# A change to a kernel

A Trainium2 kernel in Tile. Each change is traced through the code before it is run; then its result is given, and at the end why.

## The inputs

From the reference program:

~~~python
D_MODEL = 1024
BATCH = 1
SEQ = 256
DEPTH = 1
DEC_BATCH = 1
DEC_SEQ = 32
PAST_LEN = 256
CHUNK = 64
A_HEADS = 4
A_HEAD_DIM = 256
A_WIDTH = A_HEADS * A_HEAD_DIM
B_HEADS = 8
B_HEAD_DIM = 128
B_WIDTH = B_HEADS * B_HEAD_DIM
IDX_HEADS = 8
IDX_DIM = 64
TOPK_MAX = 256
Q_BLOCK = 16
N_BUCKETS = 32
MAX_DISTANCE = 128
LN_EPS = 1e-5
HEAD_NORM_EPS = 1e-6
DN_ALPHA = (2 * DEPTH) ** 0.25
DN_BETA = (8 * DEPTH) ** -0.25
COL_SIZES = (A_WIDTH, A_WIDTH, A_WIDTH, A_WIDTH, A_WIDTH, A_HEADS, A_HEADS,
             B_WIDTH, B_WIDTH, B_WIDTH, B_WIDTH, IDX_HEADS * IDX_DIM, IDX_DIM, IDX_HEADS,
             D_MODEL, D_MODEL)
IN_COLS = sum(COL_SIZES)
kernel_name = 'hybrid_mlstm_dsa_stream_step'
_drawn_inputs = setup_inputs
def setup_inputs(seed: int = 0) -> dict:
    key = jax.random.key(seed)
    ks = jax.random.split(key, 20)
    nrm = lambda i, shape: jax.random.normal(ks[i], shape, jnp.float32)
    return {
        'x_prompt': nrm(0, (BATCH, SEQ, D_MODEL)),
        'x_sample': nrm(1, (DEC_BATCH, DEC_SEQ, D_MODEL)),
        'cache_k': nrm(2, (DEC_BATCH, PAST_LEN, B_HEADS, B_HEAD_DIM)),
        'cache_v': nrm(3, (DEC_BATCH, PAST_LEN, B_HEADS, B_HEAD_DIM)),
        'cache_idx_k': nrm(4, (DEC_BATCH, PAST_LEN, IDX_DIM)),
        'state_C': nrm(5, (DEC_BATCH, A_HEADS, A_HEAD_DIM, A_HEAD_DIM)) * 0.1,
        'state_n': nrm(6, (DEC_BATCH, A_HEADS, A_HEAD_DIM)) * 0.5,
        'state_m': nrm(7, (DEC_BATCH, A_HEADS)),
        'w_in': nrm(8, (D_MODEL, IN_COLS)) * (D_MODEL ** -0.5),
        'b_gates': jnp.concatenate([0.1 * nrm(9, (A_HEADS,)),
                                    jnp.linspace(3.0, 6.0, A_HEADS, dtype=jnp.float32) + 0.01 * nrm(10, (A_HEADS,))]),
        'a_norm_g': 1.0 + 0.01 * nrm(11, (A_WIDTH,)),
        'w_out_a': nrm(12, (A_WIDTH, D_MODEL)) * (A_WIDTH ** -0.5) * DN_BETA,
        'w_out_b': nrm(13, (B_WIDTH, D_MODEL)) * (B_WIDTH ** -0.5) * DN_BETA,
        'w_o': nrm(14, (D_MODEL, D_MODEL)) * (D_MODEL ** -0.5) * DN_BETA,
        'rel_bias': 0.2 * nrm(15, (N_BUCKETS, B_HEADS)),
        'ln_g': 1.0 + 0.01 * nrm(16, (D_MODEL,)),
        'ln_b': 0.01 * nrm(17, (D_MODEL,)),
    }
def setup_inputs(seed=0):
    import zlib
    import numpy as np
    out = dict(_drawn_inputs(seed))
    spreads = {}
    factors = {'cache_k': 4.35,
     'cache_v': 3.473,
     'cache_idx_k': 3.929,
     'a_norm_g': 8.0,
     'w_out_b': 2.891,
     'rel_bias': 8.0,
     'ln_g': 5.714,
     'ln_b': 5.743}
    for name, (base, spread) in spreads.items():
        noise = np.random.default_rng([zlib.crc32(name.encode()), seed]).standard_normal(out[name].shape)
        drawn = base * np.exp(spread * noise) if base else spread * noise
        out[name] = __import__('jax').numpy.asarray(drawn.astype(out[name].dtype))
    for name, factor in factors.items():
        out[name] = (out[name] * factor).astype(out[name].dtype)
    return out
~~~

## The kernel

This version passes the check below. Parts that the changes do not touch are left out, as marked.

~~~python
from collections import defaultdict
from contextlib import ExitStack
import numpy as np
import concourse.bass as bass
import concourse.tile as tile
from concourse import mybir
from concourse._compat import with_exitstack
F32 = mybir.dt.float32
F32R = mybir.dt.float32r
BF = mybir.dt.bfloat16
AF = mybir.ActivationFunctionType
OP = mybir.AluOpType
AX = mybir.AxisListType
PSUM = bass.MemoryType.PSUM
DRAM = bass.MemoryType.DRAM
D = 1024
TP = 256
TS = 32
T = TP + TS
KT = D // 128
AH, AD = 4, 256
BH, BD = 8, 128
IH, ID = 8, 64
CHUNK = 64
WARM = 20
FILL = 3
MID = 4
RAMP = 3
CALM = 8
PAST = 256
ALPHA = 2.0 ** 0.25
LN_EPS = 1e-5
HEAD_EPS = 1e-6
NREL = 576
REL0 = 287
MASK = -1e30
NOT_ADMISSIBLE = -3.0e38
TAKEN = -3.39e38
TAKEN_LIMIT = -3.2e38
SIZES = [("qa", 1024), ("ka", 1024), ("va", 1024), ("oa", 1024), ("za", 1024), ("ia", 4), ("fa", 4),
         ("qb", 1024), ("kb", 1024), ("vb", 1024), ("zb", 1024), ("qi", 512), ("ki", 64), ("wi", 8),
         ("ga", 1024), ("gb", 1024)]
START = {}
# ... lines 44 to 47 left out
def tile_order():
    order = [("sm", 0)] + [("qi", j) for j in range(4)]
    for h in range(BH):
        order += [("qb", h), ("kb", h), ("vb", h)]
    for h in range(AH):
        for n in ("qa", "ka", "va"):
            order += [(n, 2 * h), (n, 2 * h + 1)]
    order += [("zb", j) for j in range(8)]
    for h in range(AH):
        for j in (2 * h, 2 * h + 1):
            order += [("oa", j), ("za", j)]
    for j in range(8):
        order += [("gb", j), ("wb", j)]
    for j in range(8):
        order += [("ga", j), ("wa", j)]
    order += [("wo", j) for j in range(6)] + [("wn", 0), ("wn", 1)]
    return order
ORDER = tile_order()
NT = len(ORDER)
POS = {t: i for i, t in enumerate(ORDER)}
def ap_of(t, offset, dims):
    return bass.AP(tensor=t.tensor, offset=t.offset + offset, ap=dims)
@with_exitstack
def body(ctx, tc, a, o):
    nc = tc.nc
    pe, act, dve, pool, sp = nc.tensor, nc.scalar, nc.vector, nc.gpsimd, nc.sync
    P = ctx.enter_context(tc.tile_pool(name="keep", bufs=1))
    ps = ctx.enter_context(tc.tile_pool(name="ps", bufs=1, space=PSUM))
    dr = ctx.enter_context(tc.tile_pool(name="dr", bufs=1, space=DRAM))
    ctx.enter_context(tc.manual_schedule())
    def sb(name, shape, dt=F32, tag=None, bufs=1):
        return P.tile(shape, dt, name=name, tag=tag or name, bufs=bufs)
    def bank(name, n=512):
        return ps.tile([128, 512], F32, name=name, tag="side", bufs=6)
    jobs = defaultdict(list)
    procs = []
    def at(slot, fn, *args):
        jobs[slot].append((fn, args))
    def start(slot, gen):
        at(slot, procs.append, gen)
    store, lazy = {}, {}
    stage = {}
    split = {}
    high = set()
    loaded = set()
    def parts(t):
        n = (4, 2, 2)[t] if t < 3 else 1
        f = KT * 128 // n
        return [slice(c * f, (c + 1) * f) for c in range(n)]
    def load_tile(t):
        if t >= NT or t in loaded:
            return
        loaded.add(t)
        stage[t] = sb(f"wst{t}", [128, KT * 128], tag="wst", bufs=4)
        for s in parts(t):
            load_part(t, s)
    def load_part(t, s):
        sp.dma_start(stage[t][:, s], a["w"][:, t, s])
    def split_hi(t, part=None):
        if t >= NT or t in high:
            return
        load_tile(t)
        if t not in split:
            split[t] = (sb(f"wh{t}", [128, KT * 128], F32R, tag="wh", bufs=4),
                        sb(f"wl{t}", [128, KT * 128], F32R, tag="wl", bufs=4))
        for s in parts(t) if part is None else [part]:
            act.copy(split[t][0][:, s], stage[t][:, s])
        if part is None:
            high.add(t)
    def split_lo(t, part=None):
        if t >= NT:
            return
        wh, wl = split[t]
        for s in parts(t) if part is None else [part]:
            dve.tensor_tensor(wl[:, s], stage[t][:, s], wh[:, s].bitcast(F32), OP.subtract)
    xst = sb("xst", [128, KT, T], tag="a4")
    xh = sb("xh", [128, KT, T], F32R)
    xl = sb("xl", [128, KT, T], F32R)
    warm = sb("warm", [128, 256], BF)
    pool.memset(warm, 0.0)
    wp = bank("warm_p")
    def keep_warm(n):
        for _ in range(n):
            pe.matmul(wp[:, :256], lhsT=warm[:, :128], rhs=warm, start=True, stop=True)
    keep_warm(WARM)
    early = sb("early", [128, 2064], tag="v1l")
    sel = early[:4, 0:512].rearrange("p (h c) -> p h c", h=4)
    bms = early[:, 512:1088].rearrange("p (g t) -> p g t", g=2)
    kiT = early[:, 1088:1376]
    cki = early[:, 1376:1632]
    early2 = sb("early2", [128, 2 * NREL], tag="vaT")
    oneh = early2[:32, 0:NREL]
    rtab = early2[:8, NREL:]
    stage[0] = sb("wst0", [128, KT * 128], tag="wst", bufs=4)
    loaded.add(0)
    for c in range(4):
        s = slice(2 * c, 2 * c + 2)
        sp.dma_start(xst[:, s], a["x"][:, s])
        load_part(0, parts(0)[c])
    load_tile(1)
    relb = sb("relb", [32, 8])
    sp.dma_start(relb, a["rel_bias"])
    sp.dma_start(oneh, a["onehot"])
    cst = sb("cst", [128, 192])
    sp.dma_start(cst, a["cst"])
    ident, smask, stack = cst[:, 0:128], cst[:, 128:160], cst[:, 160:192]
    small = sb("small", [4, 3])
    sp.dma_start(small, a["small"])
    load_tile(2)
    sp.dma_start(sel, a["sel"])
    for c in range(2):
        sp.dma_start(cki[64 * c:64 * c + 64], a["cache_idx_k"])
    load_tile(3)
    ang = sb("ang", [128, 8])
    sp.dma_start(ang, a["a_norm_g"])
    for c in range(4):
        s = slice(2 * c, 2 * c + 2)
        act.copy(xh[:, s], xst[:, s])
        f = parts(0)[c]
        split_hi(0, f)
        split_lo(0, f)
        dve.tensor_tensor(xl[:, s], xst[:, s], xh[:, s].bitcast(F32), OP.subtract)
    split_hi(1)
    split_lo(1)
    def bias_table():
        r = rtab
        scr = dr.tile([8, 128, 384], F32, name="rscr")
        scs = dr.tile([8, TS, 320], F32, name="rscs")
        pa = bank("rb0")
        pe.matmul(pa[:8, :512], lhsT=relb, rhs=oneh[:, :512], start=True, stop=True)
        pb = bank("rb1")
        pe.matmul(pb[:8, :64], lhsT=relb, rhs=oneh[:, 512:], start=True, stop=True)
        act.copy(r[:, :512], pa[:8, :512])
        act.copy(r[:, 512:], pb[:8, :64])
        while cur[0] < 8:
            yield
        sp.dma_start(scr, r[:, None, REL0 - 255:REL0 + 129].to_broadcast([8, 128, 384]))
        sp.dma_start(scs, r[:, None, 0:320].to_broadcast([8, TS, 320]))
        yield
        yield
        bm = sb("bm", [128, 8, 384], tag="a5")
        store["bm"] = bm
        sp.dma_start(bm[:, :, 0:256], ap_of(scr, 127, [[383, 128], [128 * 384, 8], [1, 256]]))
        for i in range(4):
            sp.dma_start(bms[32 * i:32 * i + 32],
                         ap_of(scs, i * TS * 320 + 31, [[319, TS], [4 * TS * 320, 2], [1, T]]))
        yield
        pool.tensor_copy(bm[:, :, 256:384], bm[:, :, 128:256])
# ... lines 196 to 201 left out
    wms = sb("wms", [128, TS])
    ums = sb("ums", [4, TS])
    us = sb("us", [64, TP], F32R, tag="kw", bufs=2)
    sels = sb("sels", [64, 4, 128], F32R, tag="kw", bufs=2)
    def selectors():
        pool.memset(us.bitcast(F32), 0.0)
        pool.memset(sels.bitcast(F32), 0.0)
        for c in (0, 32):
            act.copy(sels[c:c + 4], sel)
    at(6, selectors)
    decb = sb("decb", [128, 4])
    qscale = sb("qscale", [128, 4, TS])
# ... lines 214 to 244 left out
    def gates():
        ig, z = store["ig"], store["z"]
        t = [store["gt"][:, 2 + i] for i in range(4)]
        ones = store["gt"][:, 6]
# ... lines 249 to 252 left out
        yield
        dve.tensor_scalar(t[0], t[1], 2.0, None, op0=OP.add)
        yield
        dve.reciprocal(t[0], t[0])
# ... lines 257 to 259 left out
        dve.tensor_mul(t[1], t[0], t[0])
        dve.tensor_scalar(t[2], t[1], 1.0 / 17.0, None, op0=OP.mult)
        for k in range(7, 0, -1):
            dve.scalar_tensor_tensor(t[2], t[2], 1.0 / (2 * k + 1), t[1], op0=OP.add, op1=OP.mult)
# ... lines 264 to 266 left out
        yield
        dve.tensor_scalar(t[0], z, 0.0, None, op0=OP.min)
        lf = t[1]
        dve.scalar_tensor_tensor(lf, t[2], -2.0, t[0], op0=OP.mult, op1=OP.add)
        yield
        b, m = t[0], t[2]
        dve.tensor_tensor_scan(b[:, :TP], ones[:, :TP], lf[:, :TP], 0.0, op0=OP.mult, op1=OP.add)
        dve.tensor_tensor_scan(b[:, TP:], ones[:, TP:], lf[:, TP:], 0.0, op0=OP.mult, op1=OP.add)
        yield
        dve.tensor_tensor_scan(m[:, :TP], lf[:, :TP], ig[:, :TP], 0.0, op0=OP.add, op1=OP.max)
# ... lines 277 to 279 left out
        dve.tensor_sub(u, b, m)
        dve.tensor_sub(g, ig, b)
        dve.tensor_scalar(ums, u[:, TP:], small[:, 2:3], None, op0=OP.add)
        m_out = sb("m_out", [4, 2])
        dve.tensor_copy(m_out[:, 0:1], m[:, TP - 1:TP])
        dve.tensor_copy(m_out[:, 1:2], m[:, T - 1:T])
        at(cur[0] + 3, lambda: sp.dma_start(o["m"], m_out))
        yield
        emn = sb("emn", [4, T], tag="sg", bufs=3)
        wst = sb("wsr", [4, T], tag="sg", bufs=3)
        act.activation(emn, m, AF.Exp, scale=-1.0)
        act.activation(wst[:, :TP], g[:, :TP], AF.Exp, bias=u[:, TP - 1:TP])
        act.activation(wst[:, TP:], g[:, TP:], AF.Exp, bias=u[:, T - 1:T])
        dec = sb("dec", [4, 1])
        act.activation(dec, ums[:, TS - 1:TS], AF.Exp)
        dg = sb("dg", [4, 4])
        dve.tensor_scalar(dg, ident[:4, :4], dec, None, op0=OP.mult)
        yield
        yield
        p = bank("gn_p")
        for q, src in enumerate((g, emn, wst)):
            for bl in range(2):
                c = (bl * 3 + q) * 4
                pe.transpose(p[:, c:c + 4], src[:, 128 * bl:128 * bl + 128], ident[:4, :4])
            c = (2 * 3 + q) * 4
            pe.transpose(p[:TS, c:c + 4], src[:, TP:T], ident[:4, :4])
        dve.tensor_copy(gnat, p[:, 0:24].rearrange("p (a b c) -> p a b c", a=2, b=3))
        for h in range(AH):
            dve.tensor_copy(gns[32 * h:32 * h + 32], p[:TS, 24 + h:36:4])
        yield
        pb = bank("dec_p")
        pe.matmul(pb[:, 0:4], lhsT=ones[:, :128], rhs=dg, start=True, stop=True)
        for h in range(AH):
            pe.matmul(pb[:, 4 + 32 * h:36 + 32 * h], lhsT=sel[:, h], rhs=ums, start=True, stop=True)
        dve.tensor_copy(decb, pb[:, 0:4])
        act.activation(qscale, pb[:, 4:132].rearrange("p (h t) -> p h t", h=4), AF.Exp)
        yield
        act.copy(us[0:4], u[:, :TP])
        dve.tensor_tensor(us[32:36], u[:, :TP], us[0:4].bitcast(F32), OP.subtract)
        w = bank("wsp")
        for h in range(AH):
            pe.matmul(w[32 * h:32 * h + 32, 0:TS], lhsT=sel[:, h, 0:TS], rhs=u[:, TP:T], start=True, stop=True)
        dve.tensor_tensor(wms, w[:, 0:TS], smask, OP.add)
        yield
        act.activation(wms, wms, AF.Exp, bias=gns[:, 0:1])
        for h in range(AH):
            w = bank(f"w{h}")
            pe.matmul(w[:, 0:256], lhsT=sels[:, h], rhs=us, start=True, stop=True)
            act.activation(wmat[:, h, 0:256], w[:, 0:256], AF.Exp, bias=gnat[:, 0, 0, h:h + 1])
            act.activation(wmat[:, h, 256:384], w[:, 128:256], AF.Exp, bias=gnat[:, 1, 0, h:h + 1])
# ... lines 330 to 332 left out
            yield
    qst = sb("qst", [128, IH, TP], F32R, tag="cv")
    qis = sb("qis", [128, 4, TS])
    kih = sb("kih", [128, TP], F32R, tag="hn", bufs=2)
    kil = sb("kil", [128, TP], F32R, tag="hn", bufs=2)
    def evac_qi(j, p):
        act.copy(qis[:, j], p[:, TP:T])
        half = (slice(0, 64), slice(64, 128))
        for e in range(2):
            act.copy(qst[half[e], 2 * j + e], p[half[e], :TP])
        for e in range(2):
            own, other, h = half[e], half[1 - e], 2 * j + e
            dve.tensor_tensor(qst[other, h], p[own, :TP], qst[own, h].bitcast(F32), OP.subtract)
    def index():
        acc = sb("acc", [128, 384], tag="sw", bufs=2)
        accs = sb("accs", [TS, T], tag="sw", bufs=2)
        srel = [sb(f"srel{i}", [128, T], tag="ba", bufs=2) for i in range(2)]
        for par in range(2):
            q = bank(f"ixs{par}")
            base = 64 * par
            for i in range(4):
                h = 2 * i + par
                lhs = qis[base:base + 64, i]
                pe.matmul(q[32 * i:32 * i + 32, 0:256], lhsT=lhs, rhs=cki[base:base + 64], start=True, stop=True)
                pe.matmul(q[32 * i:32 * i + 32, 256:T], lhsT=lhs, rhs=kiT[base:base + 64, TP:T], start=True, stop=True)
            dve.tensor_scalar(srel[par], q[:, :T], 0.0, ws[:, par:par + 1], op0=OP.max, op1=OP.mult)
# ... lines 359 to 386 left out
        for r in range(9):
            if r % 2:
                yield
            for i, (w, rows) in enumerate(((acc[:, 256:384], 128), (acc[:, 0:256], 128), (accs, TS))):
                if r == 8 and i < 2:
                    continue
# ... lines 393 to 395 left out
            yield
        bm = store["bm"]
        mk = sb("mk", [128, 384], tag="lg", bufs=3)
        mks = srel[0]
# ... lines 400 to 403 left out
        for h in range(0, 8, 2):
            dve.tensor_tensor(bm[:, h:h + 2], bm[:, h:h + 2], mk[:, None, :].to_broadcast([128, 2, 384]), OP.add)
            if h % 4 == 0:
                yield
        dve.tensor_tensor(bms, bms, mks[:, None, :].to_broadcast([128, 2, T]), OP.add)
        store["masked"] = True
    qbT = sb("qbT", [128, 8, T], tag="a1")
    kbT = sb("kbT", [128, 8, T], tag="a2")
    vn = sb("vn", [128, 3, D], tag="a6")
    cv = sb("cv", [128, 2, D], tag="cv")
    obT = qbT
    def load_cache_k():
        lazy["ckT"] = sb("ckT", [128, 8, PAST], tag="a4")
        sp.dma_start(lazy["ckT"], a["cache_k"])
    at(18, load_cache_k)
    at(22, lambda: sp.dma_start(cv, a["cache_v"]))
    scale = float(np.float32(BD ** -0.5))
    def vb_natural(h, vt):
        p = bank(f"vbn{h}")
        for b in range(2):
            pe.transpose(p[:, 128 * b:128 * b + 128], vt[:, 128 * b:128 * b + 128], ident)
        pe.transpose(p[:TS, 256:384], vt[:, TP:T], ident)
        c = slice(128 * h, 128 * h + 128)
        act.copy(vn[:, 0:2, c], p[:, 0:256].rearrange("p (b c) -> p b c", b=2))
        act.copy(vn[:TS, 2, c], p[:TS, 256:384])
    psT = {}
    def attn_sample(g):
        while "masked" not in store:
            yield
        q = bank(f"as{g}")
        for i in range(4):
            h = 4 * g + i
            pe.matmul(q[32 * i:32 * i + 32, 0:256], lhsT=qbT[:, h, TP:T], rhs=lazy["ckT"][:, h], start=True, stop=True)
            pe.matmul(q[32 * i:32 * i + 32, 256:T], lhsT=qbT[:, h, TP:T], rhs=kbT[:, h, TP:T], start=True, stop=True)
        lg = sb(f"lgs{g}", [128, 384], tag="lg", bufs=3)[:, :T]
        st = sb(f"sts{g}", [128, 4], tag="st", bufs=3)
        dve.scalar_tensor_tensor(lg, q[:, :T], scale, bms[:, g], op0=OP.mult, op1=OP.add)
        dve.tensor_reduce(st[:, 0:1], lg, axis=AX.X, op=OP.max, negate=True)
        act.activation(lg, lg, AF.Exp, bias=st[:, 0:1], accum_out=st[:, 2:3])
        dve.reciprocal(st[:, 1:2], st[:, 2:3])
        dve.tensor_scalar(lg, lg, st[:, 1:2], None, op0=OP.mult)
        yield
        yield
        p = bank(f"aspt{g}")
        for b in range(2):
            pe.transpose(p[:, 128 * b:128 * b + 128], lg[:, 128 * b:128 * b + 128], ident)
        pe.transpose(p[:TS, 256:384], lg[:, 256:T], ident)
        pt = sb(f"pst{g}", [128, 384], tag="kw", bufs=2)
        act.copy(pt[:, 0:256], p[:, 0:256])
        act.copy(pt[:TS, 256:384], p[:TS, 256:384])
        psT[g] = pt
    def attn(h):
        while "masked" not in store or h // 4 not in psT:
            yield
        bm = store["bm"]
        q = bank(f"al{h}")
        pe.matmul(q[:, 256:384], lhsT=qbT[:, h, 0:128], rhs=kbT[:, h, 0:128], start=True, stop=True)
        pe.matmul(q[:, 0:256], lhsT=qbT[:, h, 128:256], rhs=kbT[:, h, 0:256], start=True, stop=True)
        lg = sb(f"lg{h}", [128, 384], tag="lg", bufs=3)
        st = sb(f"st{h}", [128, 8], tag="st", bufs=3)
        dve.scalar_tensor_tensor(lg, q[:, :384], scale, bm[:, h], op0=OP.mult, op1=OP.add)
        parts = (slice(0, 256), slice(256, 384))
        for i, s in enumerate(parts):
            dve.tensor_reduce(st[:, i:i + 1], lg[:, s], axis=AX.X, op=OP.max, negate=True)
        yield
        for i, s in enumerate(parts):
            act.activation(lg[:, s], lg[:, s], AF.Exp, bias=st[:, i:i + 1], accum_out=st[:, 4 + i:5 + i])
        yield
        dve.reciprocal(st[:, 2:4], st[:, 4:6])
        for i, s in enumerate(parts):
            dve.tensor_scalar(lg[:, s], lg[:, s], st[:, 2 + i:3 + i], None, op0=OP.mult)
        yield
        p = bank(f"apt{h}")
        for i, c in enumerate((256, 0, 128)):
            pe.transpose(p[:, 128 * i:128 * i + 128], lg[:, c:c + 128], ident)
        pt = sb(f"pt{h}", [128, 384], tag="sw", bufs=2)
        act.copy(pt, p[:, :384])
        yield
        c = slice(128 * h, 128 * h + 128)
        q = bank(f"av{h}")
        pe.matmul(q[:, 0:256], lhsT=vn[:, 0, c], rhs=pt[:, 0:256], start=True, stop=False)
        pe.matmul(q[:, 128:256], lhsT=vn[:, 1, c], rhs=pt[:, 256:384], start=False, stop=True)
        i = 32 * (h % 4)
        pt = psT[h // 4]
        pe.matmul(q[:, 256:T], lhsT=cv[:, 0, c], rhs=pt[:, i:i + 32], start=True, stop=False)
        pe.matmul(q[:, 256:T], lhsT=cv[:, 1, c], rhs=pt[:, 128 + i:160 + i], start=False, stop=False)
        pe.matmul(q[:, 256:T], lhsT=vn[:TS, 2, c], rhs=pt[:TS, 256 + i:288 + i], start=False, stop=True)
        act.copy(obT[:, h], q[:, :T])
    qaT = sb("qaT", [128, 8, T], tag="a3")
    kaT = sb("kaT", [128, 8, T])
    def load_states():
        lazy["stC"] = sb("stC", [128, 4, 2, 257])
        sp.dma_start(lazy["stC"], a["state_C"])
    def load_state():
        lazy["v1h"] = sb("v1h", [128, AH, 2, 258], F32R, tag="cv")
        lazy["v1l"] = sb("v1l", [128, AH, 2, 258], F32R, tag="v1l")
        pool.memset(lazy["v1h"][:, :, :, 256:258].bitcast(F32), 1.0)
        pool.memset(lazy["v1l"][:, :, :, 256:258].bitcast(F32), 0.0)
    at(POS["zb", 7], load_state)
    at(POS["qa", 6], load_states)
    def mlstm(h):
        GT = lazy["GT"]
        s = bank(f"s{h}")
        for c, n, l, r in ((0, 256, slice(0, 128), slice(0, 256)), (256, 128, slice(128, 256), slice(128, 256))):
            for kd in range(2):
                pe.matmul(s[:, c:c + n], lhsT=kaT[:, 2 * h + kd, l], rhs=qaT[:, 2 * h + kd, r],
                          start=(kd == 0), stop=(kd == 1))
        sw = sb(f"sw{h}", [128, 384], tag="sw", bufs=2)
        dve.tensor_tensor(sw, s[:, 0:384], wmat[:, h], OP.mult)
        yield
        swh = sb(f"swh{h}", [128, 384], F32R, tag="lg", bufs=3)
        swl = sb(f"swl{h}", [128, 384], F32R, tag="lg", bufs=3)
        act.copy(swh, sw)
        dve.tensor_tensor(swl, sw, swh.bitcast(F32), OP.subtract)
        v1h, v1l = lazy["v1h"][:, h], lazy["v1l"][:, h]
        p = bank(f"vt{h}")
        for kd in range(2):
            for b in range(2):
                pe.transpose(p[:, 256 * b + 128 * kd:256 * b + 128 * kd + 128],
                             lazy["vaT"][:, 2 * h + kd, 128 * b:128 * b + 128], ident)
        pv = p.rearrange("p (b c) -> p b c", b=2)
        act.copy(v1h[:, :, 0:256], pv)
        dve.tensor_tensor(v1l[:, :, 0:256], pv, v1h[:, :, 0:256].bitcast(F32), OP.subtract)
        yield
        yield
        num = [bank(f"n{h}{b}") for b in range(2)]
        for lb, c, sb_ in ((0, 0, 0), (1, 128, 0), (1, 256, 1)):
            first, last = sb_ == 0, sb_ == lb
            c = slice(c, c + 128)
            pe.matmul(num[lb][:, :258], lhsT=swh[:, c], rhs=v1h[:, sb_], start=first, stop=False)
            pe.matmul(num[lb][:, :258], lhsT=swh[:, c], rhs=v1l[:, sb_], start=False, stop=False)
            pe.matmul(num[lb][:, :258], lhsT=swl[:, c], rhs=v1h[:, sb_], start=False, stop=last)
        hn = yield from head_norm(h, num, gnat[:, :, 1, h], tag="hn", bufs=2)
        yield
        while "state_done" not in store or cur[0] <= POS["za", 2 * h + 1] + 1:
            yield
        bah, bal = branch_a()
        ba = []
        for vb in range(2):
            p = bank(f"ht{h}{vb}")
            c = slice(128 * vb, 128 * vb + 128)
            for b in range(2):
                pe.transpose(p[:, 128 * b:128 * b + 128], hn[:, b, c], ident)
            ba.append(sb(f"ba{h}{vb}", [128, TP], tag="ba", bufs=2))
            dve.tensor_tensor(ba[vb], p[:, :TP], GT[:, 2 * h + vb, :TP], OP.mult)
        yield
        for vb in range(2):
            j = 2 * h + vb
            act.copy(bah[:, j, :TP], ba[vb])
            dve.tensor_tensor(bal[:, j, :TP], ba[vb], bah[:, j, :TP].bitcast(F32), OP.subtract)
    def k_weighted(h):
# ... lines 555 to 559 left out
        for kd in range(2):
# ... lines 561 to 573 left out
        for kd in range(2):
# ... lines 575 to 581 left out
    def branch_a():
        if "bah" not in lazy:
            lazy["bah"] = sb("bah", [128, 8, T], F32R, tag="a1")
            lazy["bal"] = sb("bal", [128, 8, T], F32R, tag="a6")
        return lazy["bah"], lazy["bal"]
    def head_norm(h, num, emn, **kw):
        n = len(num)
        bs = sb(f"bs{h}", [128, n, 6], tag="bs", bufs=2)
        ag = sb(f"ag{h}", [128, n, 2], tag="ag", bufs=2)
        dd = sb(f"dd{h}", [128, n, 2], tag="dd", bufs=2)
        hn = sb(f"hn{h}", [128, n, 256], **kw)
# ... lines 593 to 604 left out
        for b in range(n):
            act.activation(hn[:, b], num[b][:, 0:256], AF.Identity, bias=dd[:, b, 0:1], scale=dd[:, b, 1:2])
        return hn
    def mlstm_sample():
        stC = lazy["stC"]
        q3 = qaT[:, :, TP:T]
        s = bank("ss")
        for h in range(AH):
            for kd in range(2):
                pe.matmul(s[32 * h:32 * h + 32, 0:TS], lhsT=kaT[:, 2 * h + kd, TP:T], rhs=q3[:, 2 * h + kd],
                          start=(kd == 0), stop=(kd == 1))
        tails = [sb(f"tail{i}", [128, 2, 4, TS], tag="ba", bufs=2) for i in range(2)]
        for kd in range(2):
            pool.tensor_copy(tails[0][:, kd], lazy["vaT"][:, kd:8:2, TP:T])
            pool.tensor_copy(tails[1][:, kd], kaT[:, kd:8:2, TP:T])
        sw = sb("sws", [128, 128], tag="sw", bufs=2)
        dve.memset(sw, 0.0)
        for h in range(AH):
            r = slice(32 * h, 32 * h + 32)
            dve.tensor_tensor(sw[r, r], s[r, 0:TS], wms[r], OP.mult)
        qs = sb("qs", [128, 8, TS])
        for h in range(AH):
            dve.tensor_tensor(qs[:, 2 * h:2 * h + 2], q3[:, 2 * h:2 * h + 2],
                              qscale[:, h:h + 1, :].to_broadcast([128, 2, TS]), OP.mult)
        yield
        p = bank("vks")
        v1 = sb("v1s", [128, 258])
        dve.memset(v1[:, 256:258], 1.0)
        for kd in range(2):
            for i, src in enumerate(tails):
                c = 256 * i + 128 * kd
                pe.transpose(p[:, c:c + 128], src[:, kd].rearrange("p h t -> p (h t)"), ident)
        act.copy(v1[:, 0:256], p[:, 0:256])
        kw = sb("kws", [128, 258], tag="sw", bufs=2)
        dve.tensor_scalar(kw[:, 0:256], p[:, 256:512], gns[:, 2:3], None, op0=OP.mult)
        yield
        stk = sb("stk", [96, 2, AH, 258], F32R, tag="a6")
        cst_k, cst_v = stk[:, 0, :, 0:256], stk[:, 1]
        hi = [sb(f"hi{i}", [128, 258], F32R, tag="kw", bufs=2) for i in range(2)]
        for i, (src, n) in enumerate(((kw, 256), (v1, 258))):
            act.copy(hi[i][:, :n], src[:, :n])
            for h in range(AH):
                r = slice(32 * h, 32 * h + 32)
                dst = stk[:, i, h, :n]
                lo, hh = ((64, (0, 32)), (32, (0, 64)))[i]
                dve.tensor_tensor(dst[lo:lo + 32], src[r, :n], hi[i][r, :n].bitcast(F32), OP.subtract)
                for c in hh:
                    act.copy(dst[c:c + 32], src[r, :n])
                if h % 2:
                    yield
        num = bank("ns")
        pe.matmul(num[:, :257], lhsT=sw, rhs=v1[:, :257], start=True, stop=False)
        for kd in range(2):
            for h in range(AH):
                pe.matmul(num[32 * h:32 * h + 32, :257], lhsT=qs[:, 2 * h + kd], rhs=stC[:, h, kd],
                          start=False, stop=(kd == 1))
        hn = yield from head_norm("s", [num], gns[:, 1:2])
        yield
        for h in range(AH):
            k, v = cst_k[:, h], cst_v[:, h]
            for kd in range(2):
                p = bank(f"cs{h}{kd}")
                pe.matmul(p[:, :258], lhsT=k[:, 128 * kd:128 * kd + 128], rhs=v, start=True, stop=True)
                dve.scalar_tensor_tensor(stC[:, h, kd], stC[:, h, kd], decb[:, h:h + 1], p[:, :257],
                                         op0=OP.mult, op1=OP.add)
            yield
        store["state_done"] = True
        at(cur[0] + 2, lambda: sp.dma_start(o["C_sample"], stC))
        while cur[0] <= POS["za", 7] + 1:
            yield
        GT = lazy["GT"]
        bah, bal = branch_a()
        p = bank("hts")
        for vb in range(2):
            pe.transpose(p[:, 128 * vb:128 * vb + 128], hn[:, 0, 128 * vb:128 * vb + 128], ident)
        ba = sb("bas", [128, 2, 4, TS], tag="ba", bufs=2)
        for vb in range(2):
            dve.tensor_tensor(ba[:, vb], p[:, 128 * vb:128 * vb + 128].rearrange("p (h t) -> p h t", h=4),
                              GT[:, vb:8:2, TP:T], OP.mult)
        yield
        for vb in range(2):
            act.copy(bah[:, vb:8:2, TP:T], ba[:, vb])
            dve.tensor_tensor(bal[:, vb:8:2, TP:T], ba[:, vb], bah[:, vb:8:2, TP:T].bitcast(F32), OP.subtract)
    mhalf = sb("mhalf", [128, 3])
    mone = sb("mone", [128, 1])
    at(20, lambda: dve.memset(mhalf, -0.5))
    at(20, lambda: dve.memset(mone, -1.0))
    tmp_sig = {}
    def halves(hi, lo, j, v):
        act.copy(lazy[hi][:, j], v)
        dve.tensor_tensor(lazy[lo][:, j], v, lazy[hi][:, j].bitcast(F32), OP.subtract)
    def evac(t, p):
        n, j = ORDER[t]
        q = p[:, :T]
        if n == "sm":
            evac_small(p)
        elif n == "qi":
            evac_qi(j, p)
        elif n == "qb":
            act.copy(qbT[:, j], q)
        elif n == "kb":
            act.copy(kbT[:, j], q)
            if j == BH - 1:
                at(t + 3, lambda: sp.dma_start(o["k"], kbT))
        elif n == "vb":
            vt = sb(f"vt_{j}", [128, T], tag="sg", bufs=3)
            act.copy(vt, q)
            at(t + 1, vb_natural, j, vt)
            if j == BH - 1:
                at(t + 5, lambda: sp.dma_start(o["v"][0:TP].rearrange("(b p) c -> p b c", p=128), vn[:, 0:2]))
                at(t + 5, lambda: sp.dma_start(o["v"][TP:T], vn[:TS, 2]))
        elif n == "qa":
            act.copy(qaT[:, j], q)
        elif n == "ka":
            act.mul(kaT[:, j], q, AD ** -0.5)
        elif n == "va":
            if j == 0:
                lazy["vaT"] = sb("vaT", [128, 8, T], tag="vaT")
            act.copy(lazy["vaT"][:, j], q)
        elif n == "zb":
            if j == 0:
                lazy["bbh"] = sb("bbh", [128, 8, T], F32R, tag="a4")
                lazy["bbl"] = sb("bbl", [128, 8, T], F32R, tag="a2")
            sg = sb(f"sg{t}", [128, T], tag="sg", bufs=3)
            act.activation(sg, q, AF.Sigmoid)
            dve.tensor_tensor(sg, q, sg, OP.mult)
            dve.tensor_tensor(sg, sg, obT[:, j], OP.mult)
            at(t + 2, halves, "bbh", "bbl", j, sg)
        elif n == "oa":
            if j == 0:
                lazy["GT"] = sb("GT", [128, 8, T], tag="a5")
            act.activation(lazy["GT"][:, j], q, AF.Sigmoid)
        elif n == "za":
            sg = sb(f"sg{t}", [128, T], tag="sg", bufs=3)
            act.activation(sg, q, AF.Sigmoid)
# ... lines 740 to 761 left out
    def moving(n):
        if n == "wb":
            return lazy["bbh"], lazy["bbl"]
        if n == "wa":
            return lazy["bah"], lazy["bal"]
        if n == "wo":
            return lazy["mxh"], lazy["mxl"]
        return xh, xl
    def product(t, side):
        n, j = ORDER[t]
        h, l = moving(n)
        wh, wl = split.pop(t)
        p = ps.tile([128, 512], F32, name=f"pj{t}", tag="proj", bufs=2)
# ... lines 775 to 784 left out
    def load_tail():
        lazy["xn"] = sb("xn", [128, 2, D], tag="vaT")
        sq = sb("sq", [128, 6, 256], tag="stC")
        lazy["zs"], lazy["gs"], lazy["bs"] = (sq[:, i] for i in range(3))
        lazy["xs"] = xs = sq[:, 3:6].rearrange("p a b -> p (a b)")
        lazy["bst"] = sb("bst", [128, 2, 7, 6], tag="sg", bufs=3)
        lazy["bss"] = sb("bss", [128, 5, 6])
        sp.dma_start(lazy["xn"], a["x_nat"][0:TP].rearrange("(b p) c -> p b c", p=128))
        sp.dma_start(xs[0:TS], a["x_nat"][TP:T, 0:768])
        sp.dma_start(xs[96:128, 0:256], a["x_nat"][TP:T, 768:1024])
    def load_affine():
        lazy["z"] = sb("z_", [128, 2, D], tag="xl")
        gb = sb("lngb", [128, 2, D], tag="xh")
        lazy["g"], lazy["b"] = gb[:, 0], gb[:, 1]
        for n, src in (("g", "ln_g"), ("b", "ln_b")):
            sp.dma_start(lazy[n], ap_of(a[src], 0, [[0, 128], [1, D]]))
            for q in range(4):
                sp.dma_start(lazy[n + "s"][32 * q:32 * q + 32], ap_of(a[src], 256 * q, [[0, 32], [1, 256]]))
    at(POS["ga", 3], load_tail)
    at(POS["wo", 0], load_affine)
    def residual_sample(q, c, x, p):
        r = slice(32 * q, 32 * q + 32)
        zs, bss = lazy["zs"], lazy["bss"]
        dve.scalar_tensor_tensor(zs[r, c], x, ALPHA, p, op0=OP.mult, op1=OP.add)
        if c.stop == 256:
            dve.bn_stats(bss[r, 4 if q < 3 else 3], zs[r])
            if q < 3:
                dve.tensor_copy(bss[96:128, q], bss[r, 4])
    def y_natural(j, yt):
        p = bank(f"y{j}")
        c = slice(128 * j, 128 * j + 128)
        for b in range(2):
            pe.transpose(p[:, 128 * b:128 * b + 128], yt[:, 128 * b:128 * b + 128], ident)
        pe.transpose(p[:TS, 256:384], yt[:, TP:T], ident)
        z, bst = lazy["z"], lazy["bst"]
        residual_sample(j // 2, slice(128 * (j % 2), 128 * (j % 2) + 128), lazy["xs"][:TS, c], p[:TS, 256:384])
        dve.scalar_tensor_tensor(z[:, :, c], lazy["xn"][:, :, c], ALPHA,
                                 p[:, 0:256].rearrange("p (b c) -> p b c", b=2), op0=OP.mult, op1=OP.add)
        for b in range(2):
            dve.bn_stats(bst[:, b, j], z[:, b, c])
    def last_columns(b):
        p = ps.tile([128, 512], F32, name=f"pn{b}", tag="proj", bufs=2)
# ... lines 827 to 837 left out
    def inverse_deviation(b, r, records):
        mv = sb(f"mv{b}", [128, 2])
        rs = sb(f"rs{b}", [128, 1])
        dve.bn_aggr(mv[r], records)
        dve.tensor_scalar(mv[r, 1:2], mv[r, 1:2], LN_EPS, None, op0=OP.add)
        pool.tensor_tensor(rs[r], mv[r, 1:2], mhalf[r, 0:1], OP.pow)
        return mv, rs
    def finish():
        z, zs, bst, bss = lazy["z"], lazy["zs"], lazy["bst"], lazy["bss"]
        g, be = lazy["g"], lazy["b"]
        def prompt(b):
            p = last_columns(b)
            c = slice(768, 1024)
            dve.scalar_tensor_tensor(z[:, b, c], lazy["xn"][:, b, c], ALPHA, p[:, :256], op0=OP.mult, op1=OP.add)
            dve.bn_stats(bst[:, b, 6], z[:, b, c])
            mv, rs = inverse_deviation(b, slice(0, 128), bst[:, b].rearrange("p a b -> p (a b)"))
            dve.scalar_tensor_tensor(z[:, b], z[:, b], mv[:, 0:1], g, op0=OP.subtract, op1=OP.mult)
            return rs
        def scaled(b, rs):
            for c in (slice(0, 512), slice(512, 1024)):
                dve.scalar_tensor_tensor(z[:, b, c], z[:, b, c], rs, be[:, c], op0=OP.mult, op1=OP.add)
        def put(b, c):
            c = slice(512 * c, 512 * c + 512)
            sp.dma_start(o["y"][128 * b:128 * b + 128, c], z[:, b, c])
        def state(h):
            state_prompt(h)
            sp.dma_start(o["C_prompt"][:, h], lazy["oc"][:, h])
# ... lines 865 to 868 left out
        p = last_columns(2)
        r = slice(96, 128)
        residual_sample(3, slice(0, 256), lazy["xs"][r, 0:256], p[r, :256])
        mv, rs = inverse_deviation(2, r, bss[r, 0:4].rearrange("p a b -> p (a b)"))
        nr = sb("nr", [128, 2])
# ... lines 874 to 882 left out
        scaled(1, rs)
        pool.tensor_mul(zs, zs, lazy["gs"])
        pool.tensor_add(zs, zs, lazy["bs"])
        put(1, 0)
        state(2)
        put(1, 1)
        sp.dma_start(ap_of(o["y"], TP * D, [[256, 4], [D, TS], [1, 256]]), zs)
        state(3)
    start(POS["qi", 3] + 2, index())
    s0 = POS["vb", 7] + 4
    start(s0 - 2, attn_sample(0))
    start(s0 + 9, attn_sample(1))
    for h in range(BH):
        start(s0 + 2 + (5 * h) // 2, attn(h))
    for h in range(AH):
        start(POS["za", 2 * h + 1] - 2, mlstm(h))
    start(POS["zb", 4], mlstm_sample())
    for h in range(AH):
        at(POS["wo", 1] + h, k_weighted, h)
    cur = [0]
    def side():
        for fn, args in jobs.pop(cur[0], []):
            fn(*args)
        for g in list(procs):
            if next(g, StopIteration) is StopIteration:
                procs.remove(g)
    prev = None
    for t in range(NT - 2):
        cur[0] = t
        for i in range(4, t + 7):
            load_tile(i)
        if prev is not None and t < CALM:
            evac(t - 1, prev)
        if t >= RAMP:
            split_hi(t + 3)
            split_lo(t + 2)
        if t >= CALM:
            evac(t - 1, prev)
        prev = product(t, side)
        if t < RAMP:
            split_hi(t + 2)
            split_lo(t + 2)
            if t == RAMP - 1:
                split_hi(t + 3)
    cur[0] = NT - 2
    evac(NT - 3, prev)
    finish()
    assert not procs and not jobs, (procs, jobs)
def constants():
    cst = np.zeros((128, 192), np.float32)
# ... lines 933 to 935 left out
    cst[:, 128:160] = np.tile(np.where(s > l, MASK, 0.0)[:TS, :TS], (4, 1))
    cst[i, 160 + i % 32] = 1.0
    sel = np.zeros((4, 4, 128), np.float32)
    for h in range(4):
        sel[h, h] = 1.0
    rel = np.arange(NREL) - REL0
    n = np.abs(rel)
# ... lines 943 to 966 left out
def kernel(x_prompt, x_sample, cache_k, cache_v, cache_idx_k, state_C, state_n, state_m,
# ... lines 968 to 973 left out
    cst, sel, onehot = constants()
# ... lines 975 to 996 left out
    for name, v in ins.items():
        arrays["in_" + name] = v
        a[name] = nc.dram_tensor("in_" + name, v.shape, mybir.dt.from_np(v.dtype), kind="ExternalInput").ap()
    for name, shape in outs.items():
        o[name] = nc.dram_tensor("out_" + name, shape, F32, kind="ExternalOutput").ap()
# ... lines 1002 to 1016 left out
~~~

## The check

Each version is built for the chip and then run in the instruction-level simulator with its race detector on. The run must end, and the outputs must be finite and agree with the reference within bounds. A version can fail by a data race, a semaphore race, a deadlock, NaN or inf, wrong values, a read of memory that it has not written, or a refusal by the build. The simulator fills memory that was never written with NaN and refuses most reads of bytes that still belong to an earlier tile. Tile gives a tile its slot at its first write; tiles of one tag take their slots in the order in which the code first writes them, while other ready work may be reordered; a deadlock over slots is found when the kernel is built.

## Change 1, to the kernel above

~~~diff
--- before.py
+++ after.py
@@ -427,6 +427,15 @@
         act.copy(vn[:, 0:2, c], p[:, 0:256].rearrange("p (b c) -> p b c", b=2))
         act.copy(vn[:TS, 2, c], p[:TS, 256:384])
     psT = {}
+    def two_parts(name, src, hi_tag, lo_tag, bufs=1):
+        hi, lo = (sb(f"{name}{n}", list(src.shape), F32R, tag=t, bufs=bufs) for n, t in (("h", hi_tag), ("l", lo_tag)))
+        act.copy(hi, src)
+        dve.tensor_tensor(lo, src, hi.bitcast(F32), OP.subtract)
+        return hi, lo
+    def three(out, lh, ll, rh, rl, first=True, last=True):
+        pe.matmul(out, lhsT=lh, rhs=rh, start=first, stop=False)
+        pe.matmul(out, lhsT=lh, rhs=rl, start=False, stop=False)
+        pe.matmul(out, lhsT=ll, rhs=rh, start=False, stop=last)
     def attn_sample(g):
         while "masked" not in store:
             yield
@@ -456,9 +465,12 @@
         while "masked" not in store or h // 4 not in psT:
             yield
         bm = store["bm"]
+        qh, ql = two_parts(f"q{h}", qbT[:, h, 128:256], "qph", "qpl")
+        kh, kl = two_parts(f"k{h}", kbT[:, h, 0:256], "kph", "kpl")
+        yield
         q = bank(f"al{h}")
         pe.matmul(q[:, 256:384], lhsT=qbT[:, h, 0:128], rhs=kbT[:, h, 0:128], start=True, stop=True)
-        pe.matmul(q[:, 0:256], lhsT=qbT[:, h, 128:256], rhs=kbT[:, h, 0:256], start=True, stop=True)
+        three(q[:, 0:256], qh, ql, kh, kl)
         lg = sb(f"lg{h}", [128, 384], tag="lg", bufs=3)
         st = sb(f"st{h}", [128, 8], tag="st", bufs=3)
         dve.scalar_tensor_tensor(lg, q[:, :384], scale, bm[:, h], op0=OP.mult, op1=OP.add)
@@ -473,16 +485,20 @@
         for i, s in enumerate(parts):
             dve.tensor_scalar(lg[:, s], lg[:, s], st[:, 2 + i:3 + i], None, op0=OP.mult)
         yield
+        vh, vl = two_parts(f"v{h}", vn[:, 0, 128 * h:128 * h + 128], "vph", "vpl")
         p = bank(f"apt{h}")
         for i, c in enumerate((256, 0, 128)):
             pe.transpose(p[:, 128 * i:128 * i + 128], lg[:, c:c + 128], ident)
-        pt = sb(f"pt{h}", [128, 384], tag="sw", bufs=2)
-        act.copy(pt, p[:, :384])
+        pt = sb(f"pt{h}", [128, 128], tag="sw", bufs=2)
+        ph, pl = (sb(f"pt{n}{h}", [128, 256], F32R, tag="hn", bufs=2) for n in "hl")
+        act.copy(ph, p[:, 0:256])
+        act.copy(pt, p[:, 256:384])
+        dve.tensor_tensor(pl, p[:, 0:256], ph.bitcast(F32), OP.subtract)
         yield
         c = slice(128 * h, 128 * h + 128)
         q = bank(f"av{h}")
-        pe.matmul(q[:, 0:256], lhsT=vn[:, 0, c], rhs=pt[:, 0:256], start=True, stop=False)
-        pe.matmul(q[:, 128:256], lhsT=vn[:, 1, c], rhs=pt[:, 256:384], start=False, stop=True)
+        three(q[:, 0:256], vh, vl, ph, pl, last=False)
+        pe.matmul(q[:, 128:256], lhsT=vn[:, 1, c], rhs=pt, start=False, stop=True)
         i = 32 * (h % 4)
         pt = psT[h // 4]
         pe.matmul(q[:, 256:T], lhsT=cv[:, 0, c], rhs=pt[:, i:i + 32], start=True, stop=False)
@@ -502,12 +518,17 @@
     at(POS["zb", 7], load_state)
     at(POS["qa", 6], load_states)
     def mlstm(h):
+        d = slice(2 * h, 2 * h + 2)
+        qh, ql = two_parts(f"qa{h}", qaT[:, d, 0:256], "kw", "kw", 2)
+        kh, kl = two_parts(f"ka{h}", kaT[:, d, 0:128], "kph", "kpl")
+        yield
         GT = lazy["GT"]
         s = bank(f"s{h}")
-        for c, n, l, r in ((0, 256, slice(0, 128), slice(0, 256)), (256, 128, slice(128, 256), slice(128, 256))):
-            for kd in range(2):
-                pe.matmul(s[:, c:c + n], lhsT=kaT[:, 2 * h + kd, l], rhs=qaT[:, 2 * h + kd, r],
-                          start=(kd == 0), stop=(kd == 1))
+        for kd in range(2):
+            three(s[:, 0:256], kh[:, kd], kl[:, kd], qh[:, kd], ql[:, kd], kd == 0, kd == 1)
+        for kd in range(2):
+            pe.matmul(s[:, 256:384], lhsT=kaT[:, 2 * h + kd, 128:256], rhs=qaT[:, 2 * h + kd, 128:256],
+                      start=(kd == 0), stop=(kd == 1))
         sw = sb(f"sw{h}", [128, 384], tag="sw", bufs=2)
         dve.tensor_tensor(sw, s[:, 0:384], wmat[:, h], OP.mult)
         yield
@@ -895,7 +916,7 @@
     for h in range(BH):
         start(s0 + 2 + (5 * h) // 2, attn(h))
     for h in range(AH):
-        start(POS["za", 2 * h + 1] - 2, mlstm(h))
+        start(POS["za", 2 * h + 1] - 3, mlstm(h))
     start(POS["zb", 4], mlstm_sample())
     for h in range(AH):
         at(POS["wo", 1] + h, k_weighted, h)
~~~

### Trace

1. The hunks, in order.
   - Hunk 1 adds `two_parts` (an ACT copy into an F32R high tile, then a DVE subtract into a low tile) and `three` (three matmuls).
   - Hunk 2, in `attn`: tags `qph`, `qpl`, `kph`, `kpl`, one slot each, one more `yield`, and F32R products into `q[:, 0:256]`.
   - Hunk 3, in `attn`: tags `vph`, `vpl`; `pt` shrinks to [128,128] in `sw`; `ph`, `pl` go in `hn` (two slots); the value product is split.
   - Hunk 4, in `mlstm`: `qh`, `ql` of shape [128,2,256] in tag `kw` (two slots), `kh`, `kl` in `kph`, `kpl`, one more `yield`, and score matmuls regrouped in bank `s{h}`.
   - Hunk 5 starts `mlstm(h)` one slot earlier.

2. Positions, from the printed `tile_order`. `sm` is 0, `qi` 1 to 4, and `vb,7` is 5+21+2 = 28. The `qa/ka/va` tiles are 29 to 52, `zb` 53 to 60, and `za,2h+1` is 64+4h. So `s0` = 32, `attn(h)` starts at 34, 36, 39, 41, 44, 46, 49, 51, `mlstm_sample` at 57, and `mlstm(h)` now at 61, 65, 69, 73. The body of `product` is partly left out; one call of `side` per tile is taken, as the slot arithmetic of `at` and `start` implies.

3. Are the new operands legal? `act.copy(hi, src)` and `dve.tensor_tensor(lo, src, hi.bitcast(F32), OP.subtract)` have the form of `split_hi` and `split_lo`. Sources are SBUF tiles starting at partition 0, so both DVE inputs start in one quadrant. In hunk 3 `pl` reads `p[:, 0:256]` from PSUM and `ph` from SBUF, which is one PSUM input, and the Trainium skill's PSUM page allows at most one. Shapes: `qh[:, kd]` is [128,256], `kh[:, kd]` is [128,128], and outputs are 256 columns inside one bank. These are consistent.

4. Do the accumulation flags hold? In `av{h}`, `three(..., last=False)` opens with `start=True` over columns 0:256 and the next two add. The `vn[:, 1, c]` matmul adds to 128:256 with `start=False`. Only then does `q[:, 256:T]` use `start=True`; by the skill's PSUM page that clears bits and not data, and nothing later adds to 0:256. In `s{h}`, both `kd` trips over 0:256 finish before the 256:384 group opens. In `al{h}` the 256:384 group is a single matmul finished before `three` starts. The sums are right: high·high, high·low, low·high, with only low·low dropped.

5. Does the extra stage in `attn` outlive a reused buffer? With no earlier wait, `attn(7)` runs 51 (parts), 52 (scores), 53, 54, 55 (transposes, `vh`), 56 (values).
   - `bbl` takes `kbT`'s tag `a2` at slot 55; the last `kbT` read is at 52.
   - `stk` takes `vn`'s tag `a6` at 59; the last `vn` read is at 56.
   - `v1h` takes `cv` at 60; the last read is at 56.
   - `obT[:, 7]` is written at 56 and read by the `zb,7` evacuation at 61.
   Every one of these is ordered in the code.

6. Do the single-slot tags collide between heads? `qph/kph` are written in stage 0 and read in stage 1; starts are at least two slots apart, so head h's read is emitted before head h+1's write. `vph` and the `hn` pair live from stage 4 to stage 5, with the same spacing. The three `lg` slots: `attn(2)` holds 40 to 43, `lgs1` 41 to 43, `attn(3)` 42 to 45, so three at most. The time at which `masked` is set lies in left-out lines of `index`, so bunched starts cannot be excluded. Even then the blocked writer is ACT or DVE, while the release is a PE matmul whose operands were emitted earlier, so no cycle shows.

7. Space: the new tags cost 2×512 + 2×1024 + 2×512 = 4096 bytes per partition. `kw` does not grow, since `sels` already fills 4·128·4 = 2048 bytes and `qh` needs 2·256·4 = 2048. The large printed tags come to roughly 200 KiB, but several tiles are allocated in left-out lines, so the total cannot be formed. This stays an open risk, not a finding.

8. Who else holds `kw` when `mlstm(0)` takes two of it? The last attention readers of `psT` are at slot 56. Then `mlstm_sample` declares `hi = [... tag="kw", bufs=2 ...]`. Stepping its generator:
   - 57: scores, `sws`, `qs`; first `yield`.
   - 58: `vks`, `v1s`, `kws`; second `yield`.
   - 59: i = 0, `act.copy(hi[0])`, h = 0, 1; `yield` at `h % 2`.
   - 60: i = 0, h = 2, 3; `yield`.
   - 61: i = 1, `act.copy(hi[1])`, h = 0, 1; `yield`.
   - 62: i = 1, h = 2, 3; `yield`.
   - 63: `num` matmuls.
   So both slots are filled by slot 61, `hi[0]` is last read at 60, and `hi[1]` is last read at 62.

9. What does `mlstm(0)` do at slot 61? It is appended to `procs` at 61, behind `mlstm_sample`, so it runs second in that slot. `act.copy(qah0)` makes the first write of a `kw` tile and gets `hi[0]`'s slot, whose readers at 59 and 60 are already emitted. `dve.tensor_tensor(qal0, ...)` then makes the next first write. The only other `kw` slot is `hi[1]`'s. Its remaining readers are the subtractions `dve.tensor_tensor(dst[lo:lo + 32], src[r, :n], hi[i][r, :n].bitcast(F32), OP.subtract)` for h = 2 and 3, emitted at slot 62, on DVE.

10. Does that close into a cycle? The DVE order in the code is: subtractions h = 0, 1; `qal0`; then, at slot 62, subtractions h = 2, 3. `qal0` waits for the release of `hi[1]`; the release waits for h = 2, 3; those stand behind `qal0` in the same queue. The skill's PSUM page says the VectorE queue is strict FIFO. Under `tc.manual_schedule()`, if the code order is the queue order, nothing breaks this. Only a scheduler that pulled the h = 2, 3 subtractions ahead would escape: they need only `v1`, `hi[1]` and `stk`, none of which depends on `qal0`.

11. Was this present before? The old `mlstm` took no `kw` tile, so `hi` had the tag to itself after `psT`. Starting at the old slot 62 would have placed `qal0` after the h = 2, 3 subtractions, since `mlstm_sample` runs first. The earlier start and the new tag together make the cycle.

12. Later heads: `mlstm(1)` at slot 65 takes `kw` after `qah0/qal0` are read at 62, and `kph/kpl` likewise. `sw0` at 62 takes `kws`'s slot, last read at 60, while `sws` stays until 63. Those places are sound.

13. Weighing. Arithmetic, flags, operands and the other tag lifetimes close. Space cannot be totalled. The strongest fault is the DVE write of `qal0` waiting for a slot held by `hi[1]`, whose last readers are later on the same in-order queue. It should be met as a slot deadlock when the kernel is built. The remaining doubt is whether work is reordered around the blocked write, and a space refusal comes second. The forecast is a deadlock.

Verdict before the run: it deadlocks (chance of passing: 24 in 100).

### Result

The version deadlocked.

~~~text
DeadlockException: Deadlock detected!
Tile wst68_3077 (needed by I-3078, InstDMACopy from kernel.py::105) is waiting for a slot of tag 'wst' of pool 'keep' (bufs=4); all of that tag's slots are held by wst64_2884, wst65_2931, wst66_2978, wst67_3025.
Tile qa0l_3058 (needed by I-3060, InstTensorTensor from kernel.py::433) is waiting for a slot of tag 'kw' of pool 'keep' (bufs=2); all of that tag's slots are held by hi1_2958, qa0h_3057.
Tile wh66_3131 (needed by I-3133, InstTensorCopy from kernel.py::114) is waiting for a slot of tag 'wh' of pool 'keep' (bufs=4); all of that tag's slots are held by wh62_2933, wh63_2980, wh64_3027, wh65_3079.
If the tiles on a line above must be live at the same time, raise bufs= for their tag or give some of them another tag.
  line 1023, in kernel: with tile.TileContext(nc) as tc:
~~~

## Trying a fix

Steps 8 to 10 found this fault: `qa0l_3058` is the tile of `qal0`, written at slot 61, and `hi1_2958` is `hi[1]`, whose last DVE readers come at slot 62. The `wst68_3077` and `wh66_3131` lines likely follow from that stall. Starting `mlstm_sample` one slot earlier puts those readers first.

~~~diff
--- before.py
+++ after.py
@@ -918,5 +918,5 @@
     for h in range(AH):
         start(POS["za", 2 * h + 1] - 3, mlstm(h))
-    start(POS["zb", 4], mlstm_sample())
+    start(POS["zb", 3], mlstm_sample())
     for h in range(AH):
         at(POS["wo", 1] + h, k_weighted, h)
~~~

`mlstm_sample` now starts at 56 and reads `hi[1]` last at 61, ahead of `mlstm(0)` in that slot. At 56 `attn(7)` still runs first, so the psT, `sw` and `vn` readers precede `hws`-stage writes: `kws` at 57, `hi` and `stk` at 58. Head starts stay. Remaining risks are left-out lines, a late `masked`, and the 4096 added bytes; space is the largest. Chance of passing: 77 in 100.

The patched version passed the check.

The run confirms that the order of starts was the fault and that the added tags fit; it was not made on a chip. The patch cures the fault and keeps every line of the change, but leaves one slot less between the last `vn` read at 56 and `stk`. The forecast's "`hws`-stage writes" names nothing in the code: `kws`, `hi` and `stk` are meant. Starting `mlstm` again at `- 2` is another place, not run.

## Why change 1 failed

A tile's first write waits for the last use of the tile that holds its slot, so that use may not stand behind the write on the same in-order queue. The Trainium skill's PSUM page gives the strict VectorE queue. Before the change the printed lines of `mlstm` took no `kw` tile, so no write of that generator could wait for `hi`.

On a chip. The build stops while the instructions are being ordered, so no program exists and nothing reaches a chip.

The trace in hindsight. Steps 8 to 10 decided it, and their slot numbers hold when recounted. Step 6's last sentence is right for the single-slot tags but not for `lg`: if four heads were bunched, the fourth DVE write of an `lg` tile would wait for transposes whose operands are scaled by DVE instructions behind that write. The runs do not report such a wait.

Step 2 rested on left-out lines of `product` (one `side` call per tile). Step 11's "had the tag to itself after `psT`" rests on the printed lines alone, since `k_weighted` is left out.

The first result settles the doubt in step 10: nothing pulled the later subtractions ahead. Step 7's space doubt is settled by the last run: the patched version keeps every tag and size of the change, and it was built and passed.

To carry over. When a change gives a generator a tag that another generator already uses, list per slot the first write and the last read of every holder, and check that no writer stands ahead of the last reader of the holder whose slot it needs on the same engine queue. Check also that this reader does not wait, through other queues, for work behind the writer; a write that finds another slot free does not wait for a slot. Moving a start by one slot can create that order, or remove it.
